# A change to a kernel

A Trainium2 kernel in raw Bass. Each change is traced through the code before it is run; then its result is given, and at the end why.

## The inputs

From the reference program:

~~~python
D_MODEL = 1024
BATCH = 1
SEQ = 256
DEPTH = 2
CHUNK = 64
Q_BLOCK = 128
SSD_HEADS = 16
SSD_HEAD_DIM = 64
SSD_INNER = SSD_HEADS * SSD_HEAD_DIM
SSD_GROUPS = 2
SSD_STATE = 128
SSD_CONV = 4
SSD_CONV_DIM = SSD_INNER + 2 * SSD_GROUPS * SSD_STATE
SB_HEADS = 8
SB_HEAD_DIM = 64
SB_WIDTH = SB_HEADS * SB_HEAD_DIM
MLA_HEADS = 8
MLA_Q_RANK = 256
MLA_KV_RANK = 128
MLA_NOPE = 64
MLA_ROPE = 32
MLA_V = 64
ROPE_THETA = 10000.0
FOX_HEADS = 8
FOX_HEAD_DIM = 64
FOX_WIDTH = FOX_HEADS * FOX_HEAD_DIM
EVEN_IN = SSD_INNER + SSD_CONV_DIM + SSD_HEADS + 3 * SB_WIDTH
EVEN_OUT = SSD_INNER + SB_WIDTH
ODD_IN = MLA_Q_RANK + MLA_KV_RANK + MLA_ROPE + 3 * FOX_WIDTH + FOX_HEADS
ODD_OUT = MLA_HEADS * MLA_V + FOX_WIDTH
MOE_GROUPS = 4
MOE_EXPERTS_PER_GROUP = 4
MOE_EXPERTS = MOE_GROUPS * MOE_EXPERTS_PER_GROUP
MOE_TOP_K = 2
MOE_FF = 256
DEEPNORM_ALPHA = (2.0 * DEPTH) ** 0.25
DEEPNORM_BETA = (8.0 * DEPTH) ** -0.25
LN_EPS = 1e-5
RMS_EPS = 1e-6
N_EVEN = (DEPTH + 1) // 2
def setup_inputs(seed=0):
    out = dict(first_inputs(seed))
    for name, value in second_inputs(seed + 1).items():
        if name != "x":
            out[name + "_2"] = value
    return out
def setup_inputs(seed=0):
    import zlib
    import numpy as np
    out = dict(_drawn_inputs(seed))
    spreads = {}
    factors = {'ev_d_skip': 6.202,
     'ev_norm_g': 2.96,
     'od_q_norm_g': 8.0,
     'od_kv_norm_g': 8.0,
     'moe_b_group': 8.0,
     'moe_b_expert': 4.306,
     'l1_da_q_norm_2': 3.183,
     'l1_da_k_norm_2': 3.714,
     'l1_da_lambda_q1_2': 2.964,
     'l1_da_lambda_q2_2': 3.185,
     'l1_da_subln_2': 3.279,
     'l1_moe_norm_2': 3.969}
    for name, (base, spread) in spreads.items():
        noise = np.random.default_rng([zlib.crc32(name.encode()), seed]).standard_normal(out[name].shape)
        drawn = base * np.exp(spread * noise) if base else spread * noise
        out[name] = __import__('jax').numpy.asarray(drawn.astype(out[name].dtype))
    for name, factor in factors.items():
        out[name] = (out[name] * factor).astype(out[name].dtype)
    return out
~~~

## The kernel

This version passes the check below. Parts that the changes do not touch are left out, as marked.

~~~python
import math
import numpy as np
import concourse.bass as bass
from concourse import mybir
F32 = mybir.dt.float32
F32R = mybir.dt.float32r
I32 = mybir.dt.int32
ALU = mybir.AluOpType
ACT = mybir.ActivationFunctionType
AX = mybir.AxisListType.X
P = 128
D = 1024
S = 256
T = S // P
DC = D // P
# ... lines 16 to 21 left out
HD = 64
SB_W = SB_H * HD
# ... lines 24 to 29 stand in the diff
SG_G = 8
SG_C = SG_W // SG_G
DA_H = 8
ROT = 16
BLK = 256
# ... lines 35 to 37 left out
ALPHA = 4.0 ** 0.25
LN_EPS, RMS_EPS = 1e-5, 1e-6
LAMBDA_INIT = 0.8 - 0.6 * math.exp(-0.3)
NEG = -1.0e30
PW = 4096
PSLOTS = 2
ROPE_THETA, ROPE_THETA_2 = 10000.0, 500000.0
def shape_tables():
# ... lines 46 to 48 left out
    return np.concatenate([np.cos(ang), np.sin(ang), np.tile(inv2[None, :], (S, 1))], axis=1).astype(np.float32)
def piece_plan():
    table = []
    def add(source, cut, a, b, shape):
        table.append((source, cut, a, b, shape))
        return len(table) - 1
    def columns(source, a, b):
        return add(source, "columns", a, b, (DC, b - a))
    def rows(source, k):
# ... lines 58 to 64 left out
    even += [("q", "feat", columns("ev_w_in", o, o + 512), 512), ("k", "feat", columns("ev_w_in", o + 512, o + 1024), 512),
             ("v", "tok", columns("ev_w_in", o + 1024, o + 1536), 512)]
# ... lines 67 to 78 stand in the diff
    spatial = add("l0_sg_w_spatial_2", "groups", 0, SG_G, (SG_G, P))
    sg_out = [rows("l0_sg_w_out_2", k) for k in range(4)]
    ends.append(len(table))
    da = [("qkv", "tok", columns("l1_da_w_qkv_2", 512 * i, 512 * (i + 1)), 512) for i in range(6)]
# ... lines 83 to 89 stand in the diff
        m = inputs[source]
        m = m[0] if source[:3] in ("ev_", "od_") else m
        if cut == "columns":
# ... lines 93 to 100 stand in the diff
    return np.concatenate(flat)
PARAMETERS = [
# ... lines 103 to 133 left out
def build(nc, w, out):
    sems = {}
    def sem(name):
        if name not in sems:
            sems[name] = nc.alloc_semaphore(name)
        return sems[name]
# ... lines 140 to 151 left out
    ident = sb("ident", [P, P])
    ones = sb("ones", [P, P])
    upto = sb("upto", [P, P])
    above = sb("above", [P, P])
    atleast = sb("atleast", [P, P])
    mask_causal = sb("mask_causal", [P, 3, P])
# ... lines 158 to 164 left out
    psum = [nc.alloc_psum_tensor(f"bank{i}", [P, 512], F32).ap() for i in range(8)]
    par, par_at = {}, 0
# ... lines 167 to 170 left out
        par[name] = ap if len(shape) == 1 else ap.rearrange("p (a b) -> p a b", a=shape[0])
        par_at += size
        if k + 1 == FIRST_PARAMETERS:
            first_par = par_at
# ... lines 175 to 181 stand in the diff
    for _, _, _, _, shape in piece_list:
        piece_at.append(piece_at[-1] + P * int(np.prod(shape)))
# ... lines 184 to 187 left out
    def piece_ap(n):
        shape = piece_list[n][4]
        return piece_flat(n) if len(shape) == 1 else piece_flat(n).rearrange("p (a b) -> p a b", a=shape[0])
    FIRST_P, FIRST_O, PHASE, MIXER = {}, {}, {}, {}
    at_p = at_o = 0
    for k, (t, plan, outs) in enumerate((("ev", even_pieces, even_out), ("od", odd_pieces, odd_out),
                                         ("sg", sg_pieces, sg_out), ("da", da_pieces, da_out))):
        FIRST_P[t], FIRST_O[t], MIXER[t] = at_p, at_o, k
# ... lines 196 to 202 stand in the diff
    def read_wait(eng, t, half, n):
        eng.wait_ge(sem(f"bank{half}_read"), FIRST_P[t] + n)
    released = {}
    for t, plan, outs in (("ev", even_pieces, even_out), ("od", odd_pieces, odd_out), ("sg", sg_pieces, sg_out),
                          ("da", da_pieces, da_out)):
        for k, (_, _, n, _) in enumerate(plan):
# ... lines 209 to 215 stand in the diff
    counts = {"dve": 0, "act": 0}
    def vlink(ins, *also):
        counts["dve"] += 1
        ins.then_inc(sem("vector_step"), 1)
        nc.vector.wait_ge(sem("vector_step"), counts["dve"])
        for s in also:
            nc.vector.sem_inc(s, 1)
    V = nc.vector
    arena_used = []
    def minus_abs(dst, x):
        return V.scalar_tensor_tensor(out=dst, in0=x, scalar=-1.0, in1=x, op0=ALU.mult, op1=ALU.min)
# ... lines 227 to 244 left out
    def tiny(*shape):
        size = int(np.prod(shape))
        at = small_at[0]
        small_at[0] += size
        assert small_at[0] <= SMALL, small_at[0]
        flat = small[:, at:at + size]
        if len(shape) == 1:
            return flat
        names = "abcd"[:len(shape)]
        return flat.rearrange(f"p ({' '.join(names)}) -> p {' '.join(names)}",
                              **{n: s for n, s in zip(names, shape)})
    def over(ap, axis, n):
        a = ap.unsqueeze(axis)
        shape = list(a.shape)
        shape[axis] = n
        return a.to_broadcast(shape)
    stats, moments = tiny(T, 2, 6), tiny(T, 2)
    sq, rstd = tiny(T), tiny(T)
    root_y, root_t = tiny(T * 2 * 16), tiny(T * 2 * 16)
    roots = {"asked": 0, "answered": 0}
    def rsqrt_scalar(act, x, n):
        roots["answered"] += 1
        act.wait_ge(sem("root_asked"), roots["answered"])
        nc.scalar.activation(root_y[:, 0:n], x, ACT.Ln).then_inc(sem("root_ln"), 1)
        act.wait_ge(sem("root_ln"), roots["answered"])
        nc.scalar.activation(root_y[:, 0:n], root_y[:, 0:n], ACT.Exp, scale=-0.5).then_inc(sem("root_found"), 1)
    def rsqrt_vector(x, dst, n):
        roots["asked"] += 1
        V.sem_inc(sem("root_asked"), 1)
        V.wait_ge(sem("root_found"), roots["asked"])
        y, u = root_y[:, 0:n], root_t[:, 0:n]
        vlink(V.tensor_tensor(u, y, y, ALU.mult))
        vlink(V.tensor_tensor(u, u, x, ALU.mult))
        vlink(V.tensor_scalar(u, u, -0.5, 1.5, ALU.mult, ALU.add))
        vlink(V.tensor_tensor(dst, u, y, ALU.mult))
# ... lines 280 to 290 left out
    def rms_scale(src, junk, n, scale_out):
        for j in range(T):
            vlink(V.tensor_tensor_reduce(out=junk, in0=src[:, j, :], in1=src[:, j, :], scale=1.0, scalar=0.0,
                                         op0=ALU.mult, op1=ALU.add, accum_out=sq[:, j:j + 1]))
        vlink(V.tensor_scalar(sq, sq, 1.0 / n, RMS_EPS, ALU.mult, ALU.add))
        rsqrt_vector(sq, scale_out, T)
# ... lines 297 to 304 left out
    def to_features_vector(t, gain=None):
        split = t in MIXER
        for b in range(DC // 2):
# ... lines 308 to 313 left out
            vlink(ins, *([sem("xt_chunks")] if split else []), *([sem("xt_ready")] if b == DC // 2 - 1 else []))
# ... lines 315 to 320 left out
        nc.tensor.matmul(bank, a_lo, b_hi, start=start, stop=False)
        nc.tensor.matmul(bank, a_hi, b_lo, start=False, stop=False)
        return nc.tensor.matmul(bank, a_hi, b_hi, start=False, stop=stop)
    pj_hi, pj_lo = parts_at("pj_hi", ffw_gu_at, DC, 512), parts_at("pj_lo", ffw_gu_at + 4 * DC * 512, DC, 512)
    xm_hi, xm_lo = parts_at("xm_hi", ffw_d_at, DC, S), parts_at("xm_lo", ffw_d_at + 4 * DC * S, DC, S)
    PLANS = {"ev": even_pieces, "od": odd_pieces, "sg": sg_pieces, "da": da_pieces}
# ... lines 327 to 331 left out
    def x_hi_scalar(act, t):
        act.wait_ge(sem("phase_done"), PHASE[t])
        for b in range(DC // 2):
            act.wait_ge(sem("xt_chunks"), DC // 2 * (MIXER[t] - 1) + b + 1)
            nc.scalar.copy(xm_hi[:, 2 * b:2 * b + 2, :], xT[:, 2 * b:2 * b + 2, :]).then_inc(sem("x_hi_ready"), 1)
    def piece_hi_scalar(act, t, n):
        if n == len(PLANS[t]):
            return
        _, _, g, cols = PLANS[t][n]
        piece_wait(act, g)
        for k in range(4):
            if n and k < 3:
                act.wait_ge(sem("pj_used"), 3 * (FIRST_P[t] + n - 1) + k + 1)
            elif n:
                full_wait(act, t, 1, n - 1)
            nc.scalar.copy(pj_hi[:, 2 * k:2 * k + 2, 0:cols], piece_ap(g)[:, 2 * k:2 * k + 2, :]).then_inc(sem("pj_hi_ready"), 1)
    def piece_lo_vector(dve, t, n, ks):
        if n == len(PLANS[t]):
            return
        _, _, g, cols = PLANS[t][n]
        for k in ks:
            dve.wait_ge(sem("pj_hi_ready"), 4 * (FIRST_P[t] + n) + k + 1)
            cs = slice(2 * k, 2 * k + 2)
# ... lines 355 to 364 stand in the diff
                    if k == 0:
                        pe.wait_ge(sem("xt_ready"), PHASE[t] + 1)
# ... lines 367 to 373 stand in the diff
                                                  (pj_hi[:, c, 0:cols], pj_lo[:, c, 0:cols]), c == 0, c == DC - 1)
                        else:
# ... lines 376 to 379 left out
                        if c == DC - 1:
                            last.then_inc(sem(f"bank{half}_full"), 1)
                if k < 3:
                    last.then_inc(sem("pj_used"), 1)
    def out_tensor(pe, t, mix, mixT, plan):
# ... lines 385 to 398 left out
        for k, n in enumerate(plan):
            piece_wait(pe, n)
# ... lines 401 to 409 left out
    def out_vector(t, mixT, n_pieces, scale, gain=None):
# ... lines 411 to 427 left out
    def attention_tensor(pe, t, units, logits, probs, probsT, value, dv):
        U0 = FIRST_U[t]
        for u in range(units + 2):
            if u < units:
                if u >= 2:
                    pe.wait_ge(sem("at_masked"), U0 + u - 1)
                logits(u, psum[u % 2]).then_inc(sem("at_logits"), 1)
            if 1 <= u <= units:
                v = u - 1
                pe.wait_ge(sem("at_probs"), U0 + v + 1)
                if v >= 2:
                    pe.wait_ge(sem("at_probst"), U0 + v - 1)
                for i in range(3):
                    last = nc.tensor.transpose(psum[2 + v % 2][:, i * P:(i + 1) * P], probs[:, v % 2, i, :], ident)
                last.then_inc(sem("at_turned"), 1)
            if u >= 2:
                v = u - 2
                pe.wait_ge(sem("at_probst"), U0 + v + 1)
                if v >= 2:
                    pe.wait_ge(sem("at_written"), U0 + v - 1)
                for i, (j, s) in enumerate(TRI):
                    last = nc.tensor.matmul(psum[4 + v % 2][:, j * dv:(j + 1) * dv], probsT[:, v % 2, i, :], value(v, s),
                                            start=(s == 0), stop=(s == j))
                last.then_inc(sem("at_outputs"), 1)
    def attention_scalar(act, t, units, masked, nbias, probs, sums, probsT):
        U0 = FIRST_U[t]
        for u in range(units + 1):
            if u < units:
                act.wait_ge(sem("at_masked"), U0 + u + 1)
                if u >= 2:
                    act.wait_ge(sem("at_turned"), U0 + u - 1)
                for j, (a, b) in enumerate(((0, 1), (1, 3))):
                    ins = nc.scalar.activation(probs[:, u % 2, a:b, :], masked[:, u % 2, a:b, :], ACT.Exp,
                                               bias=nbias[:, u, j:j + 1], scale=-1.0, accum_out=sums[:, u, j:j + 1])
                ins.then_inc(sem("at_probs"), 1)
            if u >= 1:
                v = u - 1
                act.wait_ge(sem("at_turned"), U0 + v + 1)
                if v >= 2:
# ... lines 467 to 473 stand in the diff
                V.wait_ge(sem("at_logits"), U0 + u + 1)
# ... lines 475 to 480 stand in the diff
                                                 accum_out=nbias[:, u, j:j + 1])
                ins.then_inc(sem("at_masked"), 1)
            if u >= 2:
                v = u - 2
                V.wait_ge(sem("at_outputs"), U0 + v + 1)
                vlink(V.reciprocal(sums[:, v, :], sums[:, v, :]))
                write(v, psum[4 + v % 2], sums[:, v, :], sem("at_written"))
# ... lines 488 to 508 left out
    def phases_gpsimd(pool):
        pool.sem_inc(sem("down_split1"), DOWN_CREDIT)
        plan = [(0, w["ln1_g"][0], w["ln1_b"][0]), (1, w["ln2_g"][0], w["ln2_b"][0]),
# ... lines 512 to 524 left out
    ca = carver()
# ... lines 526 to 630 left out
        A = nc.scalar
# ... lines 632 to 638 left out
        for n, (name, _, _, _) in enumerate(even_pieces):
# ... lines 640 to 643 left out
                A.activation(zs[:, 0, n * 512:(n + 1) * 512], b0, ACT.Silu).then_inc(sem("bank0_read"), 1)
            elif name == "xbc":
                c = 4 * (n - 2)
                A.copy(xp[:, c:c + 2, 3:], b0.rearrange("p (c t) -> p c t", c=2)).then_inc(sem("bank0_read"), 1)
            elif name == "dt":
                A.copy(dt_raw[:, 0, :], b0[:, 0:SSD_H]).then_inc(sem("bank0_read"), 1)
            elif name == "q":
                A.mul(sbq[:, 0:2, :], b0.rearrange("p (c t) -> p c t", c=2), HD ** -0.5)\
                    .then_inc(sem("bank0_read"), 1)
            elif name == "k":
                A.copy(sbk[:, 0:2, :], b0.rearrange("p (c t) -> p c t", c=2)).then_inc(sem("bank0_read"), 1)
            else:
                A.copy(sbv[:, 0, :], b0).then_inc(sem("bank0_read"), 1)
# ... lines 657 to 665 left out
        A.activation(dt_e, dt_e, ACT.Ln, bias=1.0).then_inc(sem("ev_dt_terms"), 1)
# ... lines 667 to 709 left out
        for n, (name, _, _, _) in enumerate(even_pieces):
# ... lines 711 to 719 left out
            read = sem("bank1_read")
# ... lines 721 to 739 left out
        vlink(V.scalar_tensor_tensor(out=dt, in0=dt_raw, scalar=0.0, in1=dt_e, op0=ALU.max, op1=ALU.add))
        dve.wait_ge(sem("ev_dt_terms"), 3)
        vlink(V.scalar_tensor_tensor(out=da, in0=dt, scalar=-1.0, in1=over(a_neg, 1, T), op0=ALU.mult, op1=ALU.mult),
              sem("ev_da_ready"))
# ... lines 744 to 860 left out
    FFS = {"m0": (0, 0, 0, MOE_GRP, 4), "m1": (16, 16, 4, MOE_GRP, 4), "ff": (32, 32, 8, 1, DENSE_FF // BLK),
# ... lines 862 to 874 left out
        b0, s0, _, _, nb = FFS[t]
# ... lines 876 to 896 left out
        last = make_step(t, u, loops, 1)
# ... lines 898 to 916 left out
            last = nc.tensor.transpose(psum[2][:, at:at + P], hid[:, st["par"], f * P:(f + 1) * P], ident)
# ... lines 918 to 942 left out
        for half in range(2):
# ... lines 944 to 968 left out
        for half in range(2):
# ... lines 970 to 975 left out
        src = h
# ... lines 977 to 1007 left out
        first = make_step("ff", 0, 0, 0)
        gate_up_tensor(pe, first, x_of(first), 0)
        gate_up_tensor(pe, first, x_of(first), 1)
        last = middle(pe, "ff", 0, step, True)
# ... lines 1012 to 1076 left out
        nc.scalar.activation(silu_buf[:, st["par"], :], psum[st["par"]][:, 0:BLK], ACT.Silu).then_inc(sem("silu_done"), 1)
# ... lines 1078 to 1081 left out
                       psum[2][:, st["par"] * BLK:(st["par"] + 1) * BLK]).then_inc(sem("hidt_hi_ready"), 1)
    def row_x_scalar(act, q):
        for half in range(2):
# ... lines 1085 to 1094 left out
        for half in range(2):
# ... lines 1096 to 1214 left out
        up = psum[st["par"]][:, BLK:2 * BLK]
        if st["col"] is None:
            ins = V.tensor_tensor(hid[:, st["par"], :], silu_buf[:, st["par"], :], up, ALU.mult)
        else:
            ins = V.scalar_tensor_tensor(out=hid[:, st["par"], :], in0=silu_buf[:, st["par"], :],
                                         scalar=row_gate[:, st["col"]:st["col"] + 1], in1=up, op0=ALU.mult, op1=ALU.mult)
# ... lines 1221 to 1224 left out
             hidT_hi[:, st["par"]].rearrange("p f t -> p (f t)")).then_inc(sem("hidt_split"), 1)
# ... lines 1226 to 1234 left out
        for half in range(2):
# ... lines 1236 to 1248 left out
        for half in range(2):
# ... lines 1250 to 1254 left out
        b0, s0, q0, n_units, nb = FFS[t]
# ... lines 1256 to 1328 left out
        for half in range(2):
# ... lines 1330 to 1335 left out
        b0, _, q0, n_units, nb = FFS[t]
# ... lines 1337 to 1393 left out
        b0, s0, q0, n_units, nb = FFS[t]
# ... lines 1395 to 1408 left out
        done, dve, act = sem(f"ov_pe_{t}"), sem(f"ov_dve_{t}"), sem(f"ov_act_{t}")
# ... lines 1410 to 1449 left out
        done, pe = sem(f"ov_dve_{t}"), sem(f"ov_pe_{t}")
# ... lines 1451 to 1496 left out
        vlink(V.tensor_reduce(out=value, in_=vals, axis=AX, op=ALU.max))
        vlink(V.tensor_tensor(r_eq[:, :, 0:n], vals, value.to_broadcast([P, T, n]), ALU.is_equal))
        vlink(V.tensor_tensor(r_sc[:, :, 0:n], r_eq[:, :, 0:n], over(rank[:, 0:n], 1, T), ALU.mult))
        vlink(V.tensor_reduce(out=r_m2, in_=r_sc[:, :, 0:n], axis=AX, op=ALU.max))
# ... lines 1501 to 1504 left out
        cols = 20 if grouped else MOE2_E
        first_weights_vector(dve, t, (0, 1, 2, 3))
        dve.wait_ge(sem("route_logits"), ROUTER[t] + 1)
        src = psum[4][:, 0:32 * T].rearrange("p (j n) -> p j n", j=T)[:, :, 0:cols]
# ... lines 1509 to 1540 left out
        rows = psum[7][:, 0:16].rearrange("p (j n) -> p j n", j=T)
        vlink(V.scalar_tensor_tensor(out=row_of, in0=rows, scalar=1.0, in1=member, op0=ALU.add, op1=ALU.mult))
        vlink(V.tensor_scalar(row_of, row_of, -1.0, None, ALU.add))
        pick_vector(dve, t, 0, FFS[t][2])
        vlink(V.tensor_reduce(out=r_sum[:, 0], in_=psum[7][:, 16:24], axis=AX, op=ALU.max))
# ... lines 1546 to 1553 left out
        vlink(V.tensor_reduce(out=r_sum, in_=r_two[:, :, 0:n], axis=AX, op=ALU.add))
# ... lines 1555 to 1575 left out
    def normed_vector(t, gain=None):
        dst = normed
        rms_scale(h, junk_row, D, rstd)
        for j in range(T):
            last = [sem("normed")] if j else []
            if gain is None:
                vlink(V.tensor_scalar(dst[:, j, :], h[:, j, :], rstd[:, j:j + 1], None, ALU.mult), *last)
            else:
# ... lines 1584 to 1702 stand in the diff
        vlink(V.tensor_tensor(a, x1, cos, ALU.mult))
        vlink(V.tensor_tensor(b, x2, sin, ALU.mult))
        vlink(V.tensor_tensor(c, x2, cos, ALU.mult))
        vlink(V.tensor_tensor(d, x1, sin, ALU.mult))
        vlink(V.tensor_tensor(x1, a, b, ALU.subtract))
        vlink(V.tensor_tensor(x2, c, d, ALU.add))
    def odd_vector(dve):
# ... lines 1710 to 1783 stand in the diff
        layer_norm()
        dve.sem_inc(sem("phase_done"), 1)
    ca = carver()
# ... lines 1787 to 1792 left out
    def sg_tensor(pe):
# ... lines 1794 to 1798 left out
        read_wait(pe, "sg", 0, 8)
        read_wait(pe, "sg", 1, 8)
        piece_wait(pe, sg_spatial)
# ... lines 1802 to 1816 left out
    def sg_scalar(act):
# ... lines 1818 to 1820 left out
        for n in range(8):
            piece_hi_scalar(act, "sg", n + 1)
            dst = sg_mix if n < 4 else sg_v
            for half in range(2):
                full_wait(act, "sg", half, n)
# ... lines 1826 to 1869 left out
    ca = carver()
    ca(3 * D)
    MAPS = 2 * DA_H
# ... lines 1873 to 1877 left out
    da_masked, da_probs, da_probsT = ca(2, 3, P), ca(2, 3, P), ca(2, 3, P)
# ... lines 1879 to 1906 left out
        def logits(u, bank):
            r = slice((u % 2) * 64, (u % 2) * 64 + 64)
            qq, kk = da_qkT[r, u // 2, :], da_qkT[r, DA_H + u // 2, :]
            nc.tensor.matmul(bank[:, 0:P], qq[:, 0:P], kk[:, 0:P], start=True, stop=True)
            return nc.tensor.matmul(bank[:, P:3 * P], qq[:, P:S], kk, start=True, stop=True)
        attention_tensor(pe, "dat", MAPS, logits, da_probs, da_probsT,
                         lambda u, s: da_v[:, s, (u // 2) * P:(u // 2 + 1) * P], P)
        out_tensor(pe, t, da_mix, da_mixT, da_out)
    def da_scalar(act):
        A = nc.scalar
# ... lines 1917 to 1924 left out
            A.copy(dst, psum[2 * (n % 3)]).then_inc(sem("bank0_read"), 1)
        act.wait_ge(sem("da_reduced"), 1)
        A.activation(cs_sin, ang, ACT.Sin)
        A.activation(half_sin, ang, ACT.Sin, scale=0.5).then_inc(sem("da_terms"), 1)
# ... lines 1929 to 1933 left out
    def da_vector(dve):
# ... lines 1935 to 1943 left out
        vlink(V.tensor_tensor(ang, par["tables"][:, :, 32:40], over(posf, 2, 8), ALU.mult))
# ... lines 1945 to 1955 left out
        for n in range(6):
            piece_lo_vector(dve, "da", n + 1, (0, 1, 2))
            full_wait(dve, "da", 1, n)
            dst = da_qk[:, 1].rearrange("p m d -> p (m d)")[:, n * 512:(n + 1) * 512] if n < 4 else \
                da_v[:, 1, (n - 4) * 512:(n - 3) * 512]
            vlink(V.tensor_copy(dst, psum[2 * (n % 3) + 1]), sem("bank1_read"))
            piece_lo_vector(dve, "da", n + 1, (3,))
        read_wait(dve, "da", 0, 6)
# ... lines 1964 to 1974 left out
        for j in range(T):
# ... lines 1976 to 1979 left out
            cos, sin = (over(x[:, j, :], 1, 2 * MAPS) for x in (cs_cos, cs_sin))
            rope(da_qk[:, j, :, 0:8], da_qk[:, j, :, 8:16], cos, sin, da_tmps)
        vlink(V.memset(at_sums, 0.0), sem("da_rotated"))
# ... lines 1983 to 1986 left out
        def write(u, bank, scale, done):
            src = bank[:, 0:T * P].rearrange("p (j d) -> p j d", j=T)
            if u % 2 == 0:
                vlink(V.tensor_tensor(da_first, src, over(scale, 2, P), ALU.mult), done)
            else:
# ... lines 1992 to 1998 stand in the diff
            vlink(V.tensor_tensor(sqv, y, y, ALU.mult))
            vlink(V.tensor_reduce(out=da_hs[:, j, :], in_=sqv, axis=AX, op=ALU.add))
# ... lines 2001 to 2003 left out
        for j in range(T):
            y = da_mix[:, j, :].rearrange("p (h d) -> p h d", d=P)
            vlink(V.tensor_tensor(y, y, over(da_hs[:, j, :], 2, P), ALU.mult))
            vlink(V.tensor_tensor(y, y, over(par["subln"], 1, DA_H), ALU.mult), *([sem("mix_ready")] if j else []))
# ... lines 2008 to 2010 left out
    with block as block:
        @block.sync
        def _(sp):
# ... lines 2014 to 2016 left out
            for k in range(4):
                cols = slice(k * PW // 4, (k + 1) * PW // 4)
                sp.dma_start(piece_flat(0)[:, cols], piece_source(0)[:, cols]).then_inc(sem(f"first_landed{k}"), 16)
# ... lines 2020 to 2085 left out
    return np.concatenate(parts, axis=4).reshape(e * n // BLK, P, DC, 2 * BLK)
# ... lines 2087 to 2094 left out
    for t, (gate, up, down) in weights.items():
# ... lines 2096 to 2122 left out
~~~

## The check

Each version is built for the chip and then run in the instruction-level simulator with its race detector on. The run must end, and the outputs must be finite and agree with the reference within bounds. A version can fail by a data race, a semaphore race, a deadlock, NaN or inf, wrong values, a read of memory that it has not written, or a refusal by the build. The simulator fills memory that was never written with NaN and refuses most reads of bytes that still belong to an earlier tile.

## Change 1, to the kernel above

~~~diff
--- before.py
+++ after.py
@@ -24,6 +24,7 @@
 Q_RANK, KV_RANK, NOPE, ROPE, V_DIM = 256, 128, 64, 32, 64
 MLA_H = 8
 MLA_K = NOPE + ROPE
+OD_CF = Q_RANK + KV_RANK + ROPE + 8
 FOX_H = 8
 FOX_W = FOX_H * HD
 SG_W = 2 * D
@@ -67,12 +68,10 @@
     even_out = [rows("ev_w_out", k) for k in range(3)]
     ends = [len(table)]
     o = Q_RANK + KV_RANK + ROPE
-    odd = [("c", "tok", columns("od_w_in", 0, o), o), ("q", "feat", columns("od_w_in", o, o + 512), 512),
-           ("k", "feat", columns("od_w_in", o + 512, o + 1024), 512),
-           ("v", "tok", columns("od_w_in", o + 1024, o + 1536), 512),
-           ("f", "tok", columns("od_w_in", o + 1536, o + 1536 + FOX_H), FOX_H)]
-    qup = add("od_w_q_up", "chunks", 0, Q_RANK, (2, MLA_H * MLA_K))
-    kvup = add("od_w_kv_up", "rows", 0, KV_RANK, (MLA_H * (NOPE + V_DIM),))
+    odd = [("cf", "tok", add("od_w_in", "two", o, o + 1536, (DC, OD_CF)), OD_CF),
+           ("q", "feat", columns("od_w_in", o, o + 512), 512), ("k", "feat", columns("od_w_in", o + 512, o + 1024), 512)]
+    up = add("od_w_q_up", "up", 0, Q_RANK, (2 * MLA_H * MLA_K + MLA_H * (NOPE + V_DIM),))
+    odd.append(("v", "tok", columns("od_w_in", o + 1024, o + 1536), 512))
     odd_out = [rows("od_w_out", k) for k in range(2)]
     ends.append(len(table))
     sg = [("z", "tok", columns("l0_sg_w_in_2", 512 * i, 512 * (i + 1)), 512) for i in range(8)]
@@ -83,7 +82,7 @@
     da_out = [rows("l1_da_w_out_2", k) for k in range(2)]
     ends.append(len(table))
     return (table, {"ev": even, "od": odd, "sg": sg, "da": da}, {"ev": even_out, "od": odd_out, "sg": sg_out, "da": da_out},
-            (qup, kvup, spatial), ends)
+            (up, spatial), ends)
 def piece_array(inputs):
     flat = []
     for source, cut, a, b, _ in piece_plan()[0]:
@@ -93,8 +92,10 @@
             m = m[:, a:b]
         elif cut == "rows":
             m = m[a:b]
-        elif cut == "chunks":
-            m = m.reshape(2, P, -1).transpose(1, 0, 2)
+        elif cut == "two":
+            m = np.concatenate([m[:, :a], m[:, b:]], axis=1)
+        elif cut == "up":
+            m = np.concatenate([m.reshape(2, P, -1).transpose(1, 0, 2).reshape(P, -1), inputs["od_w_kv_up"][0]], axis=1)
         else:
             m = m.transpose(1, 0, 2)
         flat.append(np.ascontiguousarray(m).reshape(-1))
@@ -175,7 +176,7 @@
     par["positions"] = par["positions"].bitcast(I32)
     def bcast(v):
         return v.partition_broadcast(P)
-    piece_list, plans, outs, (odd_qup, odd_kvup, sg_spatial), (EVEN_END, ODD_END, SG_END, DA_END) = piece_plan()
+    piece_list, plans, outs, (odd_up, sg_spatial), (EVEN_END, ODD_END, SG_END, DA_END) = piece_plan()
     even_pieces, odd_pieces, sg_pieces, da_pieces = (plans[t] for t in ("ev", "od", "sg", "da"))
     even_out, odd_out, sg_out, da_out = (outs[t] for t in ("ev", "od", "sg", "da"))
     piece_at = [0]
@@ -196,7 +197,8 @@
         at_p, at_o = at_p + len(plan), at_o + len(outs)
     for k, t in enumerate(("ev", "m0", "od", "m1", "sg", "ff", "da", "m2")):
         PHASE[t] = k
-    FIRST_U = {"mla": 0, "fox": MLA_H, "dat": MLA_H + FOX_H}
+    FIRST_U = {"odd": 0, "dat": MLA_H + FOX_H}
+    OD_BANK = (0, 2, 4, 6)
     ROUTER = {"m0": 0, "m1": 1, "m2": 2}
     def full_wait(eng, t, half, n):
         eng.wait_ge(sem(f"bank{half}_full"), FIRST_P[t] + n + 1)
@@ -209,7 +211,7 @@
             released[n] = ("pj_split", 4 * (FIRST_P[t] + k + 1))
         for k, n in enumerate(outs):
             released[n] = ("out_piece", FIRST_O[t] + k + 1)
-    released[odd_qup], released[odd_kvup] = ("od_qup", 1), ("od_kvup", 1)
+    released[odd_up] = ("od_kvup", 2)
     released[sg_spatial] = ("sg_w_turned", 1)
     def piece_wait(eng, n):
         eng.wait_ge(sem(f"piece_landed{n % PSLOTS}"), 16 * (n // PSLOTS + n % PSLOTS))
@@ -355,10 +357,13 @@
             V.tensor_tensor(pj_lo[:, cs, 0:cols], piece_ap(g)[:, cs, :], pj_hi[:, cs, 0:cols].bitcast(F32),
                             ALU.subtract).then_inc(sem("pj_split"), 1)
     def project_tensor(pe, t, plan):
-        for n, (_, kind, g, cols) in enumerate(plan):
+        for n in range(len(plan)):
             if n >= 3:
                 read_wait(pe, t, 0, n - 2)
                 read_wait(pe, t, 1, n - 2)
+            project_piece(pe, t, n, 2 * (n % 3))
+    def project_piece(pe, t, n, first_bank):
+            _, kind, g, cols = PLANS[t][n]
             for k in range(4):
                 if n == 0:
                     pe.wait_ge(sem("x_split"), DC // 2 * MIXER[t] + k + 1)
@@ -367,7 +372,7 @@
                 pe.wait_ge(sem("pj_split"), 4 * (FIRST_P[t] + n) + k + 1)
                 for c in (2 * k, 2 * k + 1):
                     for half in range(2):
-                        bank = psum[2 * (n % 3) + half]
+                        bank = psum[first_bank + half]
                         if kind == "tok":
                             rows_ = slice(half * P, (half + 1) * P)
                             last = three_products(bank[:, 0:cols], (xm_hi[:, c, rows_], xm_lo[:, c, rows_]),
@@ -467,7 +472,7 @@
                     act.wait_ge(sem("at_outputs"), U0 + v - 1)
                 nc.scalar.copy(probsT[:, v % 2, :, :], psum[2 + v % 2][:, 0:3 * P].rearrange("p (i t) -> p i t", i=3))\
                     .then_inc(sem("at_probst"), 1)
-    def attention_vector(t, units, scale, mask, masked, nbias, sums, write):
+    def attention_vector(t, units, look, masked, nbias, sums, write):
         U0 = FIRST_U[t]
         for u in range(units + 2):
             if u < units:
@@ -475,6 +480,7 @@
                 if u >= 2:
                     V.wait_ge(sem("at_probs"), U0 + u - 1)
                 z = psum[u % 2][:, 0:3 * P].rearrange("p (i s) -> p i s", i=3)
+                scale, mask = look(u)
                 for j, (a, b) in enumerate(((0, 1), (1, 3))):
                     ins = V.tensor_tensor_reduce(out=masked[:, u % 2, a:b, :], in0=z[:, a:b, :], in1=mask[:, a:b, :],
                                                  scale=-scale, scalar=3.0e38, op0=ALU.add, op1=ALU.min,
@@ -1584,119 +1590,132 @@
                 vlink(V.scalar_tensor_tensor(out=dst[:, j, :], in0=h[:, j, :], scalar=rstd[:, j:j + 1], in1=gain,
                                              op0=ALU.mult, op1=ALU.mult), *last)
     ca = carver()
-    c_tok = ca(T, Q_RANK + KV_RANK + ROPE)
-    fox_q, fox_k, fox_v = ca(4, S), ca(4, S), ca(T, FOX_W)
-    c_norm = ca(T, Q_RANK + KV_RANK)
+    C_ALL = Q_RANK + KV_RANK
+    c_tok = ca(T, OD_CF)
+    foxq_even, foxq_odd, foxk_even, foxk_odd = (ca(4, S) for _ in range(4))
+    fox_v = ca(T, FOX_W)
+    c_norm = ca(T, C_ALL)
     cT = ca(3, S)
-    q_cat, k_cat = ca(T, MLA_H, MLA_K), ca(T, MLA_H, MLA_K)
+    cat_flat = ca(2 * T * MLA_H * MLA_K)
+    q_cat, k_cat = (cat_flat[:, i * T * MLA_H * MLA_K:(i + 1) * T * MLA_H * MLA_K]
+                    .rearrange("p (j h d) -> p j h d", j=T, h=MLA_H) for i in range(2))
+    odd_mixT = cat_flat[:, 0:2 * 4 * S].rearrange("p (k c t) -> p k c t", k=2, c=4)
     v_mla = ca(T, MLA_H, V_DIM)
     mla_qT, mla_kT = ca(MLA_H, S), ca(MLA_H, S)
     odd_mix = ca(T, D)
-    odd_mixT = ca(2, 4, S)
     at_masked, at_probs, at_probsT = ca(2, 3, P), ca(2, 3, P), ca(2, 3, P)
-    fox_sum, fox_neg = ca(S), ca(S)
+    log_wide = ca(T, P)
     mask_chunk = ca(3, P)
     rope_a, rope_b, rope_c, rope_d = (ca(8, 16) for _ in range(4))
-    sel = odd_mixT.rearrange("p k c t -> p (k c) t")
     at_nbias, at_sums = tiny(16, 2), tiny(16, 2)
     log_f, f_e, f_x = tiny(T, FOX_H), tiny(T, FOX_H), tiny(T, FOX_H)
-    c_rstd = tiny(2, T)
+    c_ms, c_rstd = tiny(2, T), tiny(2, T)
+    fox_sums = psum[7][:, S:2 * S]
     def odd_tensor(pe):
         t = "od"
         pe.wait_ge(sem("phase_done"), 2)
         to_features_tensor(pe, t, h)
-        project_tensor(pe, t, odd_pieces)
-        n_p = len(odd_pieces)
-        read_wait(pe, "od", 0, n_p)
-        read_wait(pe, "od", 1, n_p)
+        project_piece(pe, t, 0, OD_BANK[0])
+        project_piece(pe, t, 1, OD_BANK[1])
+        pe.wait_ge(sem("od_logf"), 1)
+        nc.tensor.matmul(fox_sums[:, 0:P], log_wide[:, 0, :], upto, start=True, stop=True)
+        nc.tensor.matmul(fox_sums[:, P:S], log_wide[:, 0, :], ones, start=True, stop=False)
+        nc.tensor.matmul(fox_sums[:, P:S], log_wide[:, 1, :], upto, start=False, stop=True).then_inc(sem("od_fsum"), 1)
         pe.wait_ge(sem("od_c_normed"), 1)
         for c in range(3):
             for j in range(T):
                 last = nc.tensor.transpose(psum[6 + c // 2][:, (c % 2) * S + j * P:(c % 2) * S + (j + 1) * P],
                                            c_norm[:, j, c * P:(c + 1) * P], ident)
         last.then_inc(sem("od_c_turned"), 1)
+        project_piece(pe, t, 2, OD_BANK[2])
         pe.wait_ge(sem("od_ct_ready"), 1)
-        piece_wait(pe, odd_qup)
-        wq = piece_ap(odd_qup)
-        for j in range(T):
+        pe.wait_ge(sem("od_fsum_read"), 1)
+        piece_wait(pe, odd_up)
+        wq = piece_ap(odd_up)[:, 0:2 * MLA_H * MLA_K].rearrange("p (c n) -> p c n", c=2)
+        wkv = piece_ap(odd_up)[:, 2 * MLA_H * MLA_K:]
+        for j in range(T):
+            if j:
+                read_wait(pe, t, 0, 2)
+                read_wait(pe, t, 1, 2)
             for half, (a, b) in enumerate(((0, 512), (512, MLA_H * MLA_K))):
                 for c in range(2):
-                    last = nc.tensor.matmul(psum[2 * j + half][:, 0:b - a], cT[:, c, j * P:(j + 1) * P], wq[:, c, a:b],
+                    last = nc.tensor.matmul(psum[(6, 2)[j] + half][:, 0:b - a], cT[:, c, j * P:(j + 1) * P], wq[:, c, a:b],
                                             start=(c == 0), stop=(c == 1))
-        last.then_inc(sem("od_qup"), 1)
-        piece_wait(pe, odd_kvup)
-        wkv = piece_ap(odd_kvup)
+            last.then_inc(sem("od_qup"), 1)
         for j in range(T):
             for half in range(2):
-                last = nc.tensor.matmul(psum[4 + 2 * j + half], cT[:, 2, j * P:(j + 1) * P],
+                read_wait(pe, t, half, (1, 3)[j])
+                last = nc.tensor.matmul(psum[4 * j + half], cT[:, 2, j * P:(j + 1) * P],
                                         wkv[:, half * 512:(half + 1) * 512], start=True, stop=True)
-        last.then_inc(sem("od_kvup"), 1)
+            last.then_inc(sem("od_kvup"), 1)
+        pe.wait_ge(sem("od_qcat"), 1)
+        project_piece(pe, t, 3, OD_BANK[3])
         pe.wait_ge(sem("od_cat_ready"), 1)
         for n in range(8):
             src = (q_cat, k_cat)[n // 4]
-            if n >= 2:
-                pe.wait_ge(sem("od_cat_read"), n - 1)
+            if n >= 6:
+                pe.wait_ge(sem(f"od_cat_read{n % 2}"), 1)
             for i in range(4):
                 hd, j = 2 * (n % 4) + i // 2, i % 2
-                last = nc.tensor.transpose(psum[6 + n % 2][0:MLA_K, i * P:(i + 1) * P], src[:, j, hd, :], ident)
+                last = nc.tensor.transpose(psum[n % 6][0:MLA_K, i * P:(i + 1) * P], src[:, j, hd, :], ident)
             last.then_inc(sem("od_cat_turned"), 1)
-        pe.wait_ge(sem("od_cat_read"), 8)
-        def mla_logits(u, bank):
-            nc.tensor.matmul(bank[:, 0:P], mla_qT[0:MLA_K, u, 0:P], mla_kT[0:MLA_K, u, 0:P], start=True, stop=True)
-            return nc.tensor.matmul(bank[:, P:3 * P], mla_qT[0:MLA_K, u, P:S], mla_kT[0:MLA_K, u, :],
-                                    start=True, stop=True)
-        attention_tensor(pe, "mla", MLA_H, mla_logits, at_probs, at_probsT, lambda u, s: v_mla[:, s, u, :], V_DIM)
-        pe.wait_ge(sem("od_logf"), 1)
-        nc.tensor.matmul(psum[6][0:FOX_H, 0:P], log_f[:, 0, :], upto, start=True, stop=True)
-        nc.tensor.matmul(psum[6][0:FOX_H, P:S], log_f[:, 0, :], ones, start=True, stop=False)
-        nc.tensor.matmul(psum[6][0:FOX_H, P:S], log_f[:, 1, :], upto, start=False, stop=True)\
-            .then_inc(sem("od_fsum"), 1)
-        pe.wait_ge(sem("od_fsum_read"), 1)
-        pe.wait_ge(sem("at_written"), MLA_H)
-        def fox_logits(u, bank):
-            r = slice((u % 2) * 64, (u % 2) * 64 + 64)
-            qq, kk = fox_q[r, u // 2, :], fox_k[r, u // 2, :]
-            for j, (a, b) in enumerate(((0, P), (P, 3 * P))):
-                nc.tensor.matmul(bank[:, a:b], fox_sum[0:FOX_H, j * P:(j + 1) * P], sel[0:FOX_H, u, 0:b - a],
-                                 start=True, stop=False)
-                nc.tensor.matmul(bank[:, a:b], sel[0:FOX_H, u, 0:P], fox_neg[0:FOX_H, 0:b - a], start=False, stop=False)
-                last = nc.tensor.matmul(bank[:, a:b], qq[:, j * P:(j + 1) * P], kk[:, 0:b - a],
-                                        start=False, stop=True)
-            return last
-        attention_tensor(pe, "fox", FOX_H, fox_logits, at_probs, at_probsT,
-                         lambda u, s: fox_v[:, s, u * HD:(u + 1) * HD], HD)
+        for half in range(2):
+            pe.wait_ge(sem(f"od_cat_read{half}"), 4)
+            read_wait(pe, t, half, 4)
+        def logits(u, bank):
+            if u < MLA_H:
+                q, k = mla_qT[0:MLA_K, u, :], mla_kT[0:MLA_K, u, :]
+            else:
+                m = (u - MLA_H) // 2
+                q, k = (foxq_odd[:, m, :], foxk_odd[:, m, :]) if u % 2 else (foxq_even[:, m, :], foxk_even[:, m, :])
+            nc.tensor.matmul(bank[:, 0:P], q[:, 0:P], k[:, 0:P], start=True, stop=True)
+            return nc.tensor.matmul(bank[:, P:3 * P], q[:, P:S], k, start=True, stop=True)
+        def value(u, s):
+            return v_mla[:, s, u, :] if u < MLA_H else fox_v[:, s, (u - MLA_H) * HD:(u - MLA_H + 1) * HD]
+        attention_tensor(pe, "odd", MLA_H + FOX_H, logits, at_probs, at_probsT, value, HD)
         out_tensor(pe, t, odd_mix, odd_mixT, odd_out)
+    def head_ones(first, odd):
+        rows = slice(first, first + 32)
+        return over(ident[rows, first + odd:first + FOX_H:2], 2, S)
     def odd_scalar(act):
         A = nc.scalar
         x_hi_scalar(act, "od")
         piece_hi_scalar(act, "od", 0)
-        for n, (name, _, _, cols) in enumerate(odd_pieces):
-            piece_hi_scalar(act, "od", n + 1)
-            full_wait(act, "od", 0, n)
-            b0 = psum[2 * (n % 3)]
-            b0c = b0.rearrange("p (c t) -> p c t", c=2)
-            if name == "q":
-                ins = A.mul(fox_q[:, 0:2, :], b0c, HD ** -0.5)
-            elif name == "k":
-                ins = A.copy(fox_k[:, 0:2, :], b0c)
-            else:
-                ins = A.copy({"c": c_tok, "v": fox_v, "f": f_x}[name][:, 0, :], b0[:, 0:cols])
-            ins.then_inc(sem("bank0_read"), 1)
-            if name == "c":
-                rsqrt_scalar(act, sq, T)
-                rsqrt_scalar(act, sq, T)
-        act.wait_ge(sem("od_qup"), 1)
-        for j in range(T):
-            qv = q_cat[:, j].rearrange("p h d -> p (h d)")
-            A.copy(qv[:, 0:512], psum[2 * j])
-            ins = A.copy(qv[:, 512:], psum[2 * j + 1][:, 0:MLA_H * MLA_K - 512])
-        ins.then_inc(sem("od_qcat"), 1)
+        piece_hi_scalar(act, "od", 1)
+        full_wait(act, "od", 0, 0)
+        A.copy(c_tok[:, 0, :], psum[OD_BANK[0]][:, 0:OD_CF]).then_inc(sem("bank0_read"), 1)
         act.wait_ge(sem("od_f_negabs"), 1)
         A.activation(f_e, f_e, ACT.Exp).then_inc(sem("od_f_terms"), 1)
         act.wait_ge(sem("od_f_terms"), 1)
         A.activation(f_e, f_e, ACT.Ln, bias=1.0).then_inc(sem("od_f_terms"), 1)
-        attention_scalar(act, "mla", MLA_H, at_masked, at_nbias, at_probs, at_sums, at_probsT)
-        attention_scalar(act, "fox", FOX_H, at_masked, at_nbias[:, 8:], at_probs, at_sums[:, 8:], at_probsT)
+        rsqrt_scalar(act, c_ms.rearrange("p i j -> p (i j)"), 2 * T)
+        piece_hi_scalar(act, "od", 2)
+        full_wait(act, "od", 0, 1)
+        b0 = psum[OD_BANK[1]].rearrange("p (c t) -> p c t", c=2)
+        A.mul(foxq_even[0:64, 0:2, :], b0[0:64], HD ** -0.5)
+        A.mul(foxq_odd[64:P, 0:2, :], b0[64:P], HD ** -0.5).then_inc(sem("bank0_read"), 1)
+        A.copy(foxk_even[64:96], head_ones(64, 0))
+        A.copy(foxk_odd[0:32], head_ones(0, 1))
+        act.wait_ge(sem("od_fsum"), 1)
+        A.copy(foxk_even[96:P], over(fox_sums[96:P], 1, 4))
+        A.copy(foxk_odd[32:64], over(fox_sums[32:64], 1, 4)).then_inc(sem("od_fsum_read"), 1)
+        piece_hi_scalar(act, "od", 3)
+        full_wait(act, "od", 0, 2)
+        b0 = psum[OD_BANK[2]].rearrange("p (c t) -> p c t", c=2)
+        A.copy(foxk_even[0:64, 0:2, :], b0[0:64])
+        A.copy(foxk_odd[64:P, 0:2, :], b0[64:P]).then_inc(sem("bank0_read"), 1)
+        for j in range(T):
+            act.wait_ge(sem("od_qup"), j + 1)
+            qv = q_cat[:, j].rearrange("p h d -> p (h d)")
+            A.copy(qv[:, 0:512], psum[(6, 2)[j]])
+            A.copy(qv[:, 512:], psum[(7, 3)[j]][:, 0:MLA_H * MLA_K - 512]).then_inc(sem("od_qcat"), 1)
+        full_wait(act, "od", 0, 3)
+        A.copy(fox_v[:, 0, :], psum[OD_BANK[3]]).then_inc(sem("bank0_read"), 1)
+        for n in (1, 3, 5, 7):
+            act.wait_ge(sem("od_cat_turned"), n + 1)
+            A.copy((mla_qT, mla_kT)[n // 4][0:MLA_K, 2 * (n % 4):2 * (n % 4) + 2, :],
+                   psum[n % 6][0:MLA_K, :].rearrange("p (h t) -> p h t", h=2)).then_inc(sem("od_cat_read1"), 1)
+        attention_scalar(act, "odd", MLA_H + FOX_H, at_masked, at_nbias, at_probs, at_sums, at_probsT)
         rsqrt_scalar(act, sq, T)
     def rope(x1, x2, cos, sin, tmps):
         a, b, c, d = tmps
@@ -1710,74 +1729,83 @@
         vlink(V.memset(mask_chunk, 0.0))
         for i in (0, 2):
             vlink(V.memset(mask_chunk[0:64, i, 64:P], NEG))
+        vlink(V.memset(log_wide, 0.0))
         to_features_vector("od")
-        vlink(V.tensor_copy(sel[0:FOX_H], over(ident[0:FOX_H, 0:FOX_H], 2, S)))
+        tab = par["tables"]
         piece_lo_vector(dve, "od", 0, range(4))
-        for n, (name, _, _, cols) in enumerate(odd_pieces):
-            piece_lo_vector(dve, "od", n + 1, (0, 1, 2))
-            full_wait(dve, "od", 1, n)
-            b1 = psum[2 * (n % 3) + 1]
-            b1c = b1.rearrange("p (c t) -> p c t", c=2)
-            if name == "q":
-                ins = V.tensor_scalar(fox_q[:, 2:4, :], b1c, HD ** -0.5, None, ALU.mult)
-            elif name == "k":
-                ins = V.tensor_copy(fox_k[:, 2:4, :], b1c)
-            else:
-                ins = V.tensor_copy({"c": c_tok, "v": fox_v, "f": f_x}[name][:, 1, :], b1[:, 0:cols])
-            vlink(ins, sem("bank1_read"))
-            piece_lo_vector(dve, "od", n + 1, (3,))
-            if name == "c":
-                read_wait(dve, "od", 0, n + 1)
-                for i, (a, b) in enumerate(((0, Q_RANK), (Q_RANK, Q_RANK + KV_RANK))):
-                    rms_scale(c_tok[:, :, a:b], q_cat[:, 0].rearrange("p h d -> p (h d)")[:, 0:b - a], b - a, c_rstd[:, i, :])
-                    for j in range(T):
-                        vlink(V.tensor_scalar(c_norm[:, j, a:b], c_tok[:, j, a:b], c_rstd[:, i, j:j + 1], None, ALU.mult),
-                              *([sem("od_c_normed")] if i and j else []))
-        read_wait(dve, "od", 0, len(odd_pieces))
-        vlink(V.tensor_tensor(f_x, f_x, over(par["f_bias"], 1, T), ALU.add))
-        vlink(V.tensor_scalar(f_x, f_x, -1.0, None, ALU.mult))
+        piece_lo_vector(dve, "od", 1, (0,))
+        vlink(V.tensor_copy(foxq_even[96:P], head_ones(96, 0)))
+        piece_lo_vector(dve, "od", 1, (1,))
+        vlink(V.tensor_copy(foxq_odd[32:64], head_ones(32, 1)))
+        piece_lo_vector(dve, "od", 1, (2,))
+        full_wait(dve, "od", 1, 0)
+        vlink(V.tensor_copy(c_tok[:, 1, :], psum[OD_BANK[0] + 1][:, 0:OD_CF]), sem("bank1_read"))
+        piece_lo_vector(dve, "od", 1, (3,))
+        read_wait(dve, "od", 0, 1)
+        vlink(V.scalar_tensor_tensor(out=f_x, in0=c_tok[:, :, C_ALL + ROPE:], scalar=-1.0, in1=over(par["f_bias"], 1, T),
+                                     op0=ALU.mult, op1=ALU.subtract))
         vlink(minus_abs(f_e, f_x), sem("od_f_negabs"))
+        for i, (a, b) in enumerate(((0, Q_RANK), (Q_RANK, C_ALL))):
+            for j in range(T):
+                vlink(V.tensor_tensor_reduce(out=c_norm[:, j, a:b], in0=c_tok[:, j, a:b], in1=c_tok[:, j, a:b],
+                                             scale=1.0 / (b - a), scalar=0.0, op0=ALU.mult, op1=ALU.add,
+                                             accum_out=c_ms[:, i, j:j + 1]))
+        vlink(V.tensor_scalar(c_ms, c_ms, RMS_EPS, None, ALU.add))
+        rsqrt_vector(c_ms.rearrange("p i j -> p (i j)"), c_rstd.rearrange("p i j -> p (i j)"), 2 * T)
+        vlink(V.scalar_tensor_tensor(out=log_f, in0=f_x, scalar=0.0, in1=f_e, op0=ALU.max, op1=ALU.add))
+        vlink(V.tensor_copy(log_wide.rearrange("p j (q c) -> p j q c", q=4)[:, :, :, 0:FOX_H], over(log_f, 2, 4)),
+              sem("od_logf"))
+        for j in range(T):
+            for i, (a, b) in enumerate(((0, Q_RANK), (Q_RANK, C_ALL))):
+                vlink(V.tensor_scalar(c_norm[:, j, a:b], c_tok[:, j, a:b], c_rstd[:, i, j:j + 1], None, ALU.mult),
+                      *([sem("od_c_normed")] if i and j else []))
+        piece_lo_vector(dve, "od", 2, (0, 1))
+        for j in range(T):
+            pe_k = c_tok[:, j:j + 1, C_ALL:C_ALL + ROPE]
+            cos, sin = (over(tab[:, j, 16 * i:16 * i + 16], 1, 1) for i in range(2))
+            rope(pe_k[:, :, 0:16], pe_k[:, :, 16:32], cos, sin, [x[:, 0:1, :] for x in (rope_a, rope_b, rope_c, rope_d)])
+            vlink(V.tensor_copy(k_cat[:, j, :, NOPE:], over(c_tok[:, j, C_ALL:C_ALL + ROPE], 1, MLA_H)))
+        piece_lo_vector(dve, "od", 2, (2,))
+        full_wait(dve, "od", 1, 1)
+        b1 = psum[OD_BANK[1] + 1].rearrange("p (c t) -> p c t", c=2)
+        vlink(V.tensor_scalar(foxq_even[0:64, 2:4, :], b1[0:64], HD ** -0.5, None, ALU.mult))
+        vlink(V.tensor_scalar(foxq_odd[64:P, 2:4, :], b1[64:P], HD ** -0.5, None, ALU.mult), sem("bank1_read"))
+        piece_lo_vector(dve, "od", 2, (3,))
+        dve.wait_ge(sem("od_fsum"), 1)
+        vlink(V.tensor_scalar(foxq_even[64:96], over(fox_sums[64:96], 1, 4), -1.0, None, ALU.mult))
+        vlink(V.tensor_scalar(foxq_odd[0:32], over(fox_sums[0:32], 1, 4), -1.0, None, ALU.mult))
         dve.wait_ge(sem("od_c_turned"), 1)
         vlink(V.tensor_tensor(cT[:, 0:2, :], psum[6].rearrange("p (c t) -> p c t", c=2), over(par["q_norm"], 2, S), ALU.mult))
         vlink(V.tensor_scalar(cT[:, 2, :], psum[7][:, 0:S], par["kv_norm"], None, ALU.mult), sem("od_ct_ready"))
-        tab = par["tables"]
-        for j in range(T):
-            pe_k = c_tok[:, j:j + 1, Q_RANK + KV_RANK:]
-            cos, sin = (over(tab[:, j, 16 * i:16 * i + 16], 1, 1) for i in range(2))
-            rope(pe_k[:, :, 0:16], pe_k[:, :, 16:32], cos, sin, [x[:, 0:1, :] for x in (rope_a, rope_b, rope_c, rope_d)])
-        dve.wait_ge(sem("od_kvup"), 1)
-        for j in range(T):
+        piece_lo_vector(dve, "od", 3, (0, 1, 2))
+        full_wait(dve, "od", 1, 2)
+        b1 = psum[OD_BANK[2] + 1].rearrange("p (c t) -> p c t", c=2)
+        vlink(V.tensor_copy(foxk_even[0:64, 2:4, :], b1[0:64]))
+        vlink(V.tensor_copy(foxk_odd[64:P, 2:4, :], b1[64:P]), sem("bank1_read"))
+        piece_lo_vector(dve, "od", 3, (3,))
+        for j in range(T):
+            dve.wait_ge(sem("od_kvup"), j + 1)
             for half in range(2):
-                kv = psum[4 + 2 * j + half].rearrange("p (h d) -> p h d", h=4)
+                kv = psum[4 * j + half].rearrange("p (h d) -> p h d", h=4)
                 vlink(V.tensor_copy(k_cat[:, j, 4 * half:4 * half + 4, 0:NOPE], kv[:, :, 0:NOPE]))
                 vlink(V.tensor_copy(v_mla[:, j, 4 * half:4 * half + 4, :], kv[:, :, NOPE:]))
-            vlink(V.tensor_copy(k_cat[:, j, :, NOPE:], over(c_tok[:, j, Q_RANK + KV_RANK:], 1, MLA_H)))
-        dve.wait_ge(sem("od_qcat"), 1)
+        dve.wait_ge(sem("od_qcat"), 2)
         for j in range(T):
             cos, sin = (over(tab[:, j, 16 * i:16 * i + 16], 1, MLA_H) for i in range(2))
             rope(q_cat[:, j, :, NOPE:NOPE + 16], q_cat[:, j, :, NOPE + 16:], cos, sin, (rope_a, rope_b, rope_c, rope_d))
         vlink(V.memset(at_sums, 0.0), sem("od_cat_ready"))
-        for n in range(8):
+        full_wait(dve, "od", 1, 3)
+        vlink(V.tensor_copy(fox_v[:, 1, :], psum[OD_BANK[3] + 1]), sem("bank1_read"))
+        for n in (0, 2, 4, 6):
             dve.wait_ge(sem("od_cat_turned"), n + 1)
-            dst = (mla_qT, mla_kT)[n // 4]
-            vlink(V.tensor_copy(dst[0:MLA_K, 2 * (n % 4):2 * (n % 4) + 2, :],
-                                psum[6 + n % 2][0:MLA_K, :].rearrange("p (h t) -> p h t", h=2)), sem("od_cat_read"))
-        dve.wait_ge(sem("od_f_terms"), 2)
-        vlink(V.scalar_tensor_tensor(out=log_f, in0=f_x, scalar=0.0, in1=f_e, op0=ALU.max, op1=ALU.add))
-        vlink(V.tensor_scalar(log_f, log_f, -1.0, None, ALU.mult), sem("od_logf"))
-        def head_writer(off, width):
-            def write(u, bank, scale, done):
-                vlink(V.tensor_tensor(odd_mix[:, :, off + u * width:off + (u + 1) * width],
-                                      bank[:, 0:T * width].rearrange("p (j d) -> p j d", j=T),
-                                      over(scale, 2, width), ALU.mult), done)
-            return write
-        attention_vector("mla", MLA_H, MLA_K ** -0.5, mask_chunk, at_masked, at_nbias, at_sums,
-                         head_writer(0, V_DIM))
-        dve.wait_ge(sem("od_fsum"), 1)
-        vlink(V.tensor_copy(fox_sum[0:FOX_H], psum[6][0:FOX_H, 0:S]))
-        vlink(V.tensor_scalar(fox_neg[0:FOX_H], fox_sum[0:FOX_H], -1.0, None, ALU.mult), sem("od_fsum_read"))
-        attention_vector("fox", FOX_H, 1.0, mask_causal, at_masked, at_nbias[:, 8:], at_sums[:, 8:],
-                         head_writer(MLA_H * V_DIM, HD))
+            V.tensor_copy((mla_qT, mla_kT)[n // 4][0:MLA_K, 2 * (n % 4):2 * (n % 4) + 2, :],
+                          psum[n % 6][0:MLA_K, :].rearrange("p (h t) -> p h t", h=2)).then_inc(sem("od_cat_read0"), 1)
+        def look(u):
+            return (MLA_K ** -0.5, mask_chunk) if u < MLA_H else (1.0, mask_causal)
+        def write(u, bank, scale, done):
+            vlink(V.tensor_tensor(odd_mix[:, :, u * HD:(u + 1) * HD],
+                                  bank[:, 0:T * HD].rearrange("p (j d) -> p j d", j=T), over(scale, 2, HD), ALU.mult), done)
+        attention_vector("odd", MLA_H + FOX_H, look, at_masked, at_nbias, at_sums, write)
         vlink(V.memset(at_nbias[:, 0, :], 0.0), sem("mix_ready"))
         out_vector("od", odd_mixT, 2, ALPHA)
         dve.wait_ge(sem("norm_landed"), 96)
@@ -1992,7 +2020,7 @@
                 dst = da_mix[:, :, (u // 2) * P:(u // 2 + 1) * P]
                 vlink(V.tensor_tensor(dst, src, over(scale, 2, P), ALU.mult), done)
                 vlink(V.scalar_tensor_tensor(out=dst, in0=dst, scalar=neg_lam, in1=da_first, op0=ALU.mult, op1=ALU.add))
-        attention_vector("dat", MAPS, HD ** -0.5, mask_causal, da_masked, at_nbias, at_sums, write)
+        attention_vector("dat", MAPS, lambda u: (HD ** -0.5, mask_causal), da_masked, at_nbias, at_sums, write)
         for j in range(T):
             y = da_mix[:, j, :].rearrange("p (h d) -> p h d", d=P)
             sqv = da_qk[:, 0].rearrange("p m d -> p (m d)")[:, 0:D].rearrange("p (h d) -> p h d", d=P)
~~~

### Trace

1. The hunks in order.
 - `OD_CF` = 256+128+32+8 = 424.
 - The od plan becomes cf, q, k, (up), v.
 - `piece_array` gains the cuts "two" and "up".
 - `FIRST_U` becomes odd 0, dat 16; `OD_BANK` = (0, 2, 4, 6).
 - The up piece is released by `od_kvup` 2.
 - `project_piece` is split out of `project_tensor`.
 - `attention_vector` takes `look`.
 - The od buffers are recarved: `odd_mixT` lies over `cat_flat`, `log_wide` is added, and `fox_sums` is `psum[7][:, S:2*S]`.
 - The od tensor, scalar and vector streams are rewritten, with `od_cat_read0/1` replacing `od_cat_read`.
 - da passes a lambda.

2. Does the host data match its views? "two" with a=416, b=1952 keeps 416 + 8 = 424 of 1960 columns, and the flat layout is the one "columns" gives. 8·424 = 3392 and 2·768+1024 = 2560, both within PW = 4096. For "up", partition p holds two q chunks of 768, then kv row p. `wq` and `wkv` slice at 1536. This agrees.

3. Piece slots. The order is cf, q, k, up, v, out0, out1 on two alternating slots. up needs q released (`pj_split`), v needs k released, and out0 needs up released (`od_kvup` 2, reached on the j=1 trip). `FIRST_P` uses `len(plan)`, and each bank gets four reads: ACT increments `bank0_read` four times and VectorE `bank1_read` four times. The later phases' counts follow.

4. Space and names. The old od carve sums to 21440 words and the new one to 21200, so it shrinks. `tiny` grows by 4 words for `c_ms`; `SMALL` is in left-out lines. `odd_mixT` covers 2048 of the 3072 words of `cat_flat`. Those are last read by the eight cat transposes, and mixT is filled only after all attention, so the overlay is ordered.

5. Deadlock walk.
 - PE runs pieces 0 and 1, then waits `od_logf`.
 - ACT does hi(0), hi(1), copies bank 0, waits `od_f_negabs`, then answers one root.
 - VectorE does lo(1) in full, `f_negabs`, asks one root, then `od_logf` and `od_c_normed`. Asked and answered match, with n=4 on both sides.
 - ACT hi(2) needs the `pj_used` increments of piece 1, already on PE.
 - PE turns c, then needs `pj_split` of piece 2. VectorE gives lo(2,3) before it waits `od_fsum` or `od_c_turned`.
 - ACT hi(3) needs piece 2 only. VectorE publishes `od_ct_ready` before lo(3).
 - PE q-up and kv-up need reads 2, then 1 and 3, all reachable. `od_qcat` 1 then frees banks 6, 7 for v.
 No cycle appears.

6. Is `f_e` ready when VectorE forms `log_f`? The removed `od_f_terms` 2 wait leaves only `root_found`. ACT issues Ln on `f_e`, then the root's Ln and Exp, and the Exp carries that increment. The Trainium skill's PSUM page states ScalarE's queue is strict FIFO, so the increment comes behind the `f_e` write. The suspicion closes.

7. The forget-gate maths. `f_x` = -(f+bias), and `log_f` = max(f_x,0)+ln(1+e^-|f_x|) = -log sigmoid, so `fox_sums` = -F. In the even buffers, rows 64:96 hold q = -sums = F_t against selecting ones in k; rows 96:128 hold q ones against k = -F_s. The odd buffers do the same in 0:32 and 32:64. `log_wide` repeats eight heads at 32q and the rest is memset to zero. `head_ones(first, odd)` picks row first+2m+odd for pair m. All 128 rows of the four buffers are written: 64 of data, 32 and 32 extra. The logits become qk + F_t - F_s, as before.

8. RMS. `scale=1.0/(b - a)` multiplies the square before the sum, then eps is added; `c_norm` serves as junk and is rewritten afterwards. The rope part of k is turned before it is copied to `k_cat[..., NOPE:]`. `f_x` reads c_tok from 416, the last 8 columns. The values hold.

9. Banks for q-up, kv-up, v and cat.
 - q-up j=0 writes 6, 7 after `od_ct_ready` and `od_fsum_read`; j=1 writes 2, 3 after read 2.
 - kv-up writes 0, 1 after read 1, and 4, 5 after read 3.
 - v writes 6, 7 after `od_qcat` 1.
 - Cat n=0..5 writes banks 0..5 after `od_cat_ready`, which follows kvup reads and `od_qcat` 2. n=6 reuses bank 0 after `od_cat_read0` 1; n=7 reuses bank 1 after `od_cat_read1` 1.
 - Attention waits 4 on both counters and read 4.
 Each reuse has its wait.

10. Attention over 16 units. Columns 0..15 of `at_nbias` and `at_sums` exist; mla is u=0..7 and fox 8..15; the output offset u·64 gives 512 at u=8. At u=8 the handshake needs `at_masked` 7, and dat starts at 16. The counts are continuous.

11. Sharing of bank 7. After `od_fsum`, ACT reads `fox_sums[96:P]` and `[32:64]`, while PE may transpose c=2 into columns 0:256 of the same bank; ACT never waits `od_c_turned`. VectorE also reads `fox_sums` before its own `od_c_turned` wait, and its `psum[7][:, 0:S]` read is unordered with ACT's. The bytes are disjoint: columns 0:256 against 256:512. The skill's PSUM page says any two engines on one bank and quadrant at once collide, whatever the columns.
 Does this meet in time? The transposes need only `od_c_normed`. VectorE's `fox_sums` reads come after lo(2), two ropes and the q copies. ACT first makes four hi(2) copies, two q copies and two ones copies. So the PE overlap is unlikely. ACT's sums reads against VectorE's cT read are close in time, read against read. By bytes nothing races; by bank the order is missing.

12. Accumulation bits in bank 7. The start on columns P:S comes after the first sum is complete, and the transposes follow all three matmuls, so no partial sum is lost.

13. Weighing. Values, counts, slots and coverage all close. The riskiest new access is the `fox_sums` read in bank 7 beside c's transpose and the cT read. By bytes, disjoint columns keep it clear, and `od_fsum_read` with `od_ct_ready` orders the reuse by q-up. Bank-level exclusion is not closed and remains the main way to fail. A pass is the forecast, with a bank conflict as the alternative.

Verdict before the run: it passes the check (chance of passing: 69 in 100).

### Result

The version failed with a data race.

~~~text
PsumBankConflict: PSUM bank conflict (core 0): Activation READ(bank7) and the earlier PE WRITE(bank7) both use PSUM bank 7, partitions 96-127, and nothing orders them: the earlier instruction is PE instruction #1836 and engine Activation is only synchronized with PE instructions through #1830.
Prior Instruction I-2920 :  PE Matmult out=[dt.float32@bank7_set+128:[[512, 128], [1, 128]]] in=[dt.float32@ident_set:[[128, 128], [1, 128]], dt.float32@arena_set+6608:[[22312, 128], [1, 128]]] start_tensor_calc=True stop_tensor_calc=True is_transpose=True tile_size=(128, 128) tile_position=(0, 0)  update:S[od_c_turned]++1
Current Instruction I-7609 : ACT TensorCopy wait:S[od_fsum]>=1 out=[dt.float32@arena_set+2144848:[[22312, 32], [1, 1024]]] in=[dt.float32@bank7_set+49408:[[512, 32], [0, 4], [1, 256]]] 
~~~

## Trying a fix

Step 11 found this fault. ACT instruction I-7609 is the `foxk_even[96:P]` copy of `fox_sums`; PE instruction I-2920, #1836, is c's last transpose into bank 7. The wait on `od_fsum` orders PE only through #1830. The sums need a bank that the transposes leave alone.

~~~diff
--- before.py
+++ after.py
@@ -1611,5 +1611,5 @@
     log_f, f_e, f_x = tiny(T, FOX_H), tiny(T, FOX_H), tiny(T, FOX_H)
     c_ms, c_rstd = tiny(2, T), tiny(2, T)
-    fox_sums = psum[7][:, S:2 * S]
+    fox_sums = psum[1][:, 0:S]
     def odd_tensor(pe):
         t = "od"
~~~

Bank 1 is free at `od_logf`, since VectorE has copied piece 0 out. Its next writer, kv-up j=0, follows `od_fsum_read` and `od_ct_ready`, hence every read of the sums. ACT and VectorE read different quadrants there, and VectorE's cT read of bank 7 no longer meets ACT. No count or space changes. The remaining risk is a fault in the rewritten streams that the first one hid, such as an order elsewhere or a value. Chance of passing: 85 in 100.

The patched version passed the check.

The run confirms that the patched version passes, though it was not run on a chip. The patch cures the fault: the sums leave the bank that c=2's transposes write. It adds no wait and gives up no printed overlap. "The sums need a bank that the transposes leave alone" is too strong: PE could also wait, before those transposes, for both engines' reads of the sums.

## Why change 1 failed

The Trainium skill's PSUM page counts a conflict by bank and 32-partition quadrant, whatever the columns; the check's message counts the same way.

Before the change, VectorE alone read the sums and the turned c. The sums were formed in `psum[6]` after the wait for `od_cat_read` 8, and PE waited for `od_fsum_read` before it went on.

On a chip (not run), accesses that coincide raise `PSUM_COLLISION`, and colliding reads mostly return wrong data. ACT's earlier copies make overlap with the transpose unlikely, but nothing excludes it.

The trace in hindsight. Step 11 found the exact pair: "ACT never waits `od_c_turned`". It even cited the bank-and-quadrant rule, then weighed likely timing. Step 13 settled on "By bytes, disjoint columns keep it clear", which is true of the bytes but does not meet that rule, and carried an open fault into a forecast of a pass. A detector that needs an ordering asks whether a wait exists.

Step 9's "Each reuse has its wait" holds for the uses it lists, but it never listed the sums and the c=2 transposes of bank 7 among them.

By the same rule more pairs were open, none named by the message. ACT's second copy, from `fox_sums[32:64]`, is unordered with the same transposes. VectorE reads `fox_sums[64:96]` and `fox_sums[0:32]` before its wait on `od_c_turned`. Its read `psum[7][:, 0:S]` is unordered with ACT's two reads, and the rule counts read against read. The patched version has none of these pairs, because the sums left bank 7.

To carry over. When a change packs two results into one PSUM bank, check every pair of engines on each bank and 32-partition quadrant for waits, direct or through other engines, that order their accesses; disjoint columns and likely timing do not close such a pair.
